# A change to a kernel

A Trainium2 kernel in raw Bass. Each change is traced through the code before it is run; then its result is given, and at the end why.

## The inputs

From the reference program:

~~~python
D_MODEL = 1024
BATCH = 1
SEQ = 512
DEPTH = 2
HEAD_DIM = 64
MOBA_HEADS = 8
SB_HEADS = 8
MOBA_WIDTH = MOBA_HEADS * HEAD_DIM
SB_WIDTH = SB_HEADS * HEAD_DIM
ATTN_IN = 3 * (MOBA_WIDTH + SB_WIDTH)
ATTN_OUT = MOBA_WIDTH + SB_WIDTH
MOBA_BLOCK = 256
MOBA_TOPK = 3
MOBA_Q_CHUNK = 32
SB_Q_BLOCK = 128
ROPE_THETA = 500000.0
ROPE_DIMS = HEAD_DIM // 4
GDN_HEADS = 8
GDN_HEAD_DIM = 128
GDN_WIDTH = GDN_HEADS * GDN_HEAD_DIM
GDN_IN = 4 * GDN_WIDTH + 2 * GDN_HEADS
GDN_CONV = 4
GDN_CHUNK = 64
FFN_HIDDEN = -(-8 * D_MODEL // (3 * 256)) * 256
N_EVEN = (DEPTH + 1) // 2
N_ODD = DEPTH // 2
EPS = 1e-6
GRID_W = 64
CTX_LEN = 256
N_GROUPS = 4
GROUP_W = D_MODEL // N_GROUPS
A_HEADS = GROUP_W // HEAD_DIM
A_KV_HEADS = A_HEADS // 2
A_WINDOW = 128
BLK = 128
CONV_CH = GROUP_W
CONV_K = 31
C_HEADS = GROUP_W // HEAD_DIM
C_QK_DIM = HEAD_DIM // 2
C_V_DIM = HEAD_DIM
D_HEADS = GROUP_W // HEAD_DIM
NA_KH = 8
NA_KW = 16
FFN_HIDDEN_2 = -(-8 * D_MODEL // (3 * 256)) * 256
def setup_inputs(seed=0):
    out = dict(first_inputs(seed))
    for name, value in second_inputs(seed + 1).items():
        if name != "x":
            out[name + "_2"] = value
    return out
def setup_inputs(seed=0):
    import zlib
    import numpy as np
    out = dict(_drawn_inputs(seed))
    spreads = {}
    factors = {'norm_mix_g': 2.925,
     'gdn_norm_g': 5.172,
     'attn_sink_2': 8.0,
     'conv_b_2': 8.0,
     'conv_ln_g_2': 3.568,
     'conv_ln_b_2': 21.39,
     'diff_lq1_2': 8.0,
     'diff_lk1_2': 8.0,
     'diff_lq2_2': 8.0,
     'diff_lk2_2': 8.0,
     'diff_subln_g_2': 4.237,
     'na_rpb_2': 44.154,
     'norm_ffn_g': 3.169}
    for name, (base, spread) in spreads.items():
        noise = np.random.default_rng([zlib.crc32(name.encode()), seed]).standard_normal(out[name].shape)
        drawn = base * np.exp(spread * noise) if base else spread * noise
        out[name] = jnp.asarray(drawn.astype(out[name].dtype))
    for name, factor in factors.items():
        out[name] = (out[name] * factor).astype(out[name].dtype)
    return out
~~~

## The kernel

This version passes the check below. Parts that the changes do not touch are left out, as marked.

~~~python
from contextlib import ExitStack
import numpy as np
import concourse.bass as bass
from concourse import mybir
F32 = mybir.dt.float32
F32R = mybir.dt.float32r
I32 = mybir.dt.int32
ALU = mybir.AluOpType
ACT = mybir.ActivationFunctionType
AX_X = mybir.AxisListType.X
P = 128
D = 1024
# ... lines 13 to 16 left out
NT = T // P
# ... lines 18 to 28 left out
GH = 8
# ... lines 30 to 75 left out
def build_program(nc, w_tiles, d_tiles, xT, ctxT, positions, consts, params, rope_tables, bias_tables, outT):
# ... lines 77 to 87 left out
    with ctx:
# ... lines 89 to 101 left out
        SM = sb("SM", [P, 64])
# ... lines 103 to 105 left out
        with ExitStack() as mixer:
            def part(name, shape, dt=F32):
                return mixer.enter_context(nc.sbuf_tensor(name, shape, dt))
            BIG = part("BIG", [P, 32 * T])
            WORK = part("WORK", [P, 9216])
# ... lines 111 to 144 left out
        PS = ctx.enter_context(nc.psum_tensor("PS", [P, 4096], F32))
# ... lines 146 to 167 left out
        def sig(name):
            if name not in scratch:
                scratch[name] = sem(name)
            return scratch[name]
# ... lines 172 to 178 left out
        def over_tiles(eng, n, body, chain=None):
# ... lines 180 to 195 left out
        def over_pairs(eng, n, first, second, chain=None, steps=0):
# ... lines 197 to 246 left out
        def act_copy_tiles(act, name, dst, segs, n, first=0, chunks=2, nb=None, scale=1.0):
# ... lines 248 to 251 left out
            def body(t, u, i):
                act.wait_ge(tile_done, t + (g0 + 1))
                buf = (u + first) % nb
                act.activation(dst[:, bass.ds((t + first) * 2, chunks), 0:width],
                               PS[:, buf * W:buf * W + W].rearrange("p (j c) -> p j c", j=2)[:, 0:chunks, 0:width],
                               ACT.Copy, scale=scale).then_inc(evac_done, 1)
# ... lines 258 to 270 left out
        def act_token_tiles(act, name, dst, tokens, n, first, cols=256, nb=4, col0=0):
# ... lines 272 to 274 left out
            for t in range(n):
                act.wait_ge(tile_done, g0 + t + 1)
                o = (first + t) % nb * W
                act.activation(dst[:, :, col0 + t * 256:col0 + t * 256 + cols],
                               PS[:, o:o + A * 256].rearrange("p (a c) -> p a c", a=A)[:, :, 0:cols],
                               ACT.Copy).then_inc(evac_done, 1)
# ... lines 281 to 298 left out
        def round_tile(act, name, u, i, m, used=None):
# ... lines 300 to 305 left out
            act.activation(W_HI[:, b, 0:w], ring[:, g % SLOTS, 0:w], ACT.Copy).then_inc(sig("tile_rounded"), 1)
# ... lines 307 to 345 left out
        def pe_three(pe, o, w, hi, lo, x_hi, x_lo, n, wait=None):
# ... lines 347 to 353 left out
        def pe_three_pair(pe, o, w, cols, hi, lo, x_hi, x_lo, n, wait=None):
# ... lines 355 to 416 left out
        def act_out(act, name, segs, chain):
# ... lines 418 to 422 left out
            for x in range(PIECES):
                round_piece(act, name, x, heads_order(name)[2 * x] // 2)
                for k in heads_order(name)[2 * x:2 * x + 2]:
# ... lines 426 to 429 left out
                    act.activation(O_HI[:, k, 0:width], H[:, k, 0:width], ACT.Copy).then_inc(sig("heads_rounded"), 1)
# ... lines 431 to 448 left out
        def round_piece(act, name, n, x):
# ... lines 450 to 454 left out
            act.activation(W_HI[:, b, c], ring[:, g % SLOTS, c], ACT.Copy).then_inc(
# ... lines 456 to 519 left out
        def act_up(act, name, w):
            g0, e0 = G0[name], E0[name]
            apart = 2 if side(name) else 1
            def body(m, u, i):
# ... lines 524 to 529 left out
                act.activation(HID_HI[:, bass.ds(m, 1), 0:w], HIDDEN[:, v:v + 1, 0:w], ACT.Copy).then_inc(sig("hidden_rounded"), 1)
# ... lines 531 to 683 left out
        def act_rstd(act, o, c0, w, chain):
# ... lines 685 to 687 left out
            act.activation(r, r, ACT.Exp, scale=-0.5).then_inc(sig("norm_rstd"), 1)
# ... lines 689 to 695 left out
        def act_split_chunk(act, normed, w, shift, k, hi=H_HI, bufs=DC):
            act.wait_ge(sig("split_norm_scaled"), base("act", "split_norm_scaled", 1) + 1)
            act.activation(hi[:, k, 0:w], normed[:, k % bufs, 0:w], ACT.Identity, bias=shift[:, k:k + 1]).then_inc(
# ... lines 699 to 727 left out
        def dve_ada_tile(dve, layer, name, n, u, i, buf, chain, apart=4):
# ... lines 729 to 809 left out
        def act_sines(act, chain):
# ... lines 811 to 813 left out
            act.activation(SIN1, SIN1, ACT.Copy, scale=const("sign")).then_inc(sig("angles_done"), 1)
            act.preload_act_table_set("natural_log_exp_and_others")
        def act_attn_in(act, chain):
            g0 = G0["attn_in"]
            def features(m, v, i):
                next_own(act, "attn_in", round_tile, m, 2 * v, i)
                act.wait_ge(tile_done, i * 4 + (g0 + 2 * v + 1))
                act.activation(QK1[:, bass.ds(m * 2, 2), :],
                               PS[:, v * 1024:(v + 1) * 1024].rearrange("p (j c) -> p j c", j=2),
                               ACT.Copy).then_inc(evac_done, 1)
            over_pairs(act, 8, features, lambda m, v, i: None)
            for m in range(8, 12):
# ... lines 826 to 834 left out
                act.activation(V1[:, :, (m - 8) * 256:(m - 7) * 256],
                               PS[:, (m % 2) * 1024:(m % 2 + 1) * 1024].rearrange("p (a c) -> p a c", a=NT),
                               ACT.Copy).then_inc(evac_done, 1)
# ... lines 838 to 853 left out
        def dve_ada_end(dve, layer, name, chain, tiles=ADA):
            mod = MOD[:, layer % 2, :, :]
            dve.wait_ge(tile_done, G0[name] + COUNT[name])
            bias = par("ada_b").rearrange("p (l n) -> p l n", l=4)[:, layer, :]
# ... lines 858 to 883 left out
        def act_block_norm(act, chain):
# ... lines 885 to 892 left out
            act.activation(r, r, ACT.Exp, scale=-0.5).then_inc(sig("norm_rstd"), 1)
# ... lines 894 to 967 left out
        def pair_banks(tasks):
            bank, last = {}, {}
# ... lines 970 to 1012 left out
        def pe_pairs(pe, tasks):
# ... lines 1014 to 1024 left out
            bank, last_item = pair_banks(tasks)
# ... lines 1026 to 1128 left out
        def dve_pairs(dve, tasks, chain):
            step, q_item, biased, masked, added, steps = pair_table(tasks)
            outs = valued(tasks)
            bank, _ = pair_banks(tasks)
# ... lines 1133 to 1184 left out
            def scores(p, x):
# ... lines 1186 to 1192 left out
                for u in range(2):
                    dve.wait_ge(sig("pair_scores_ready"), b_s + 2 * g + u + 1)
                    a = bank_at(bank["scores", p, x], u)
                    dve.tensor_tensor(weight_tile(tasks, g, u), PS[:, a:a + T], s["bias"](u), ALU.add).then_inc(sig("pair_scores_biased"), 1)
# ... lines 1197 to 1211 left out
            for kind, p, x in pair_order(tasks):
                if kind == "maxima":
                    maxima(p, x)
                elif kind == "rows":
                    rows(p)
                elif kind == "scores":
                    scores(p, x)
                elif kind == "heads":
# ... lines 1220 to 1229 left out
        def act_pairs(act, tasks, chain):
            step, q_item, biased, masked, added, steps = pair_table(tasks)
            outs = valued(tasks)
            bank, _ = pair_banks(tasks)
# ... lines 1234 to 1240 left out
            def scores(p, x):
# ... lines 1242 to 1245 left out
                for u, unit in enumerate(task["units"]):
                    tile = weight_tile(tasks, g, u)
                    if s["bias"] is not None:
                        act.wait_ge(sig("pair_scores_biased"), b_b + 2 * biased[p, x] + u + 1)
                        act.activation(tile, tile, ACT.Exp).then_inc(sig("pair_exps_ready"), 1)
# ... lines 1251 to 1254 left out
                    a = bank_at(bank["scores", p, x], u)
                    src = PS[:, a + lo:a + hi]
                    if s["parts"][0][0] is None:
                        act.activation(tile[0:1, lo:hi], src[0:1, :], ACT.Exp, bias=unit["sink"][0:1, :]).then_inc(
                            sig("pair_exps_ready"), 1)
                    else:
                        act.activation(tile[:, lo:hi], src, ACT.Exp, scale=task["scale"]).then_inc(sig("pair_exps_ready"), 1)
            def totals(p):
# ... lines 1263 to 1266 left out
                a = bank_at(bank["totals", p, 0], 0)
                act.activation(SCALES[:, 0:w], PS[:, a:a + w], ACT.Ln).then_inc(sig("pair_totals_read"), 1)
                chain(act.activation(SM[:, 46:47], SM[:, 1:2], ACT.Copy))
                act.activation(SCALES[:, 0:w], SCALES[:, 0:w], ACT.Exp, scale=-1.0).then_inc(sig("pair_scales_ready"), 1)
            act.preload_act_table_set("natural_log_exp_and_others")
            act.activation(MINUS[:, :], const("negones"), ACT.Copy).then_inc(sig("pair_minus_ready"), 1)
            if tasks[0]["output"] == "attn_out":
                round_group(act, tasks, 0)
            for kind, p, x in pair_order(tasks):
                if kind == "scores":
                    scores(p, x)
                elif kind == "totals":
                    totals(p)
                elif kind == "maxima" and x == 0:
# ... lines 1281 to 1286 left out
        def pool_pairs(pool, tasks):
# ... lines 1288 to 1307 left out
            for p, x in steps:
# ... lines 1309 to 1322 left out
                for u in range(2):
# ... lines 1324 to 1326 left out
                    elif (p, x - 1) in masked and (p, x - 1) not in added:
# ... lines 1328 to 1333 left out
        def plain_step(c, q0, q1, masks=(), bias=None):
            return dict(parts=[(c, q0, q1, q0)], masks=masks, bias=bias)
        def main_task(units, scale, q_steps, steps, out, kinds=2, minus=None, weights_at=None):
# ... lines 1337 to 1340 left out
        def context_task(units, scale, out, minus=None):
            parts = [(4, 0, TC, 0), (5, 0, TC, TC)]
            steps = [dict(parts=parts, masks=(), bias=None)]
            if units[0]["sink"] is not None:
                steps.append(dict(parts=[(None, 0, TC, 0)], masks=(), bias=None))
# ... lines 1346 to 1368 left out
        def dve_angles(dve, chain, dst, ahead):
# ... lines 1370 to 1373 left out
            chain(dve.scalar_tensor_tensor(out=dst, in0=TMP1, scalar=-PI_A, in1=TURNS, op0=ALU.mult, op1=ALU.add))
            chain(dve.scalar_tensor_tensor(out=dst, in0=TMP1, scalar=-PI_B, in1=dst, op0=ALU.mult, op1=ALU.add))
            chain(dve.scalar_tensor_tensor(out=dst, in0=TMP1, scalar=-PI_C, in1=dst, op0=ALU.mult, op1=ALU.add))
            if ahead:
                chain(dve.tensor_scalar(dst, dst, np.pi / 2, None, ALU.add))
            dve.tensor_scalar(dst, dst, 3.1415925, -3.1415925, ALU.min, ALU.max).then_inc(sig("angles_ready"), 1)
# ... lines 1380 to 1448 left out
        def act_stick(act, chain):
            def softplus(h):
# ... lines 1451 to 1455 left out
                chain(act.activation(L, L, ACT.Exp, scale=-1.0))
                act.activation(L, L, ACT.Ln, bias=SM[:, 1:2]).then_inc(sig("log_ready"), 1)
            def weights(h):
# ... lines 1459 to 1462 left out
                act.activation(SW[h % 2], PS[:, a:a + SBW], ACT.Exp).then_inc(sig("sticks_read"), 1)
            def copy(h):
                off = (h % 2) * 64
                act.wait_ge(sig("stick_heads_ready"), h + 1)
                act.activation(H[off:off + 64, 4 + h // 2, 0:T], PS[off:off + 64, 3072:3072 + T],
                               ACT.Copy).then_inc(sig("stick_heads_copied"), 1)
# ... lines 1469 to 1509 left out
        GQ = BIG[:, 0:32 * T].rearrange("p (k t) -> p k t", k=32)
# ... lines 1511 to 1514 left out
        HF = H[:, :, :].rearrange("p k t -> p (k t)")
        KTOK = HF[:, 0:8 * T].rearrange("p (h c d) -> p h c d", h=GH, c=NT)
        VTOK = BIG[:, 16 * T:24 * T].rearrange("p (h c d) -> p h c d", h=GH, c=NT)
# ... lines 1518 to 1520 left out
        GRAW, BETA, GCUM, NCOEF, EG, EKD, EGL, GTMP = [gate_vec(n) for n in range(8)]
# ... lines 1522 to 1525 left out
        SEL = lambda v, c, h: v[:, c * GH + h:c * GH + h + 1]
# ... lines 1527 to 1529 left out
        def round_halves(act, t, u, i):
            g = G0["gdn_in"] + u
            for j in range(2):
# ... lines 1533 to 1541 left out
                act.activation(U_HI[:, j, :].rearrange("p (k c) -> p k c", k=DC), half_tile(g % SLOTS, j),
                               ACT.Copy).then_inc(sig("half_rounded"), 1)
        def round_half(act, p, j):
# ... lines 1545 to 1550 left out
            act.activation(U_HI[:, j, :].rearrange("p (k c) -> p k c", k=DC), half_tile(g % SLOTS, j),
                           ACT.Copy).then_inc(sig("half_rounded"), 1)
# ... lines 1553 to 1562 left out
        def blk(v, c):
            return v[:, c * P:(c + 1) * P]
        def by_chunk(v):
            return v.rearrange("p (c x) -> p c x", c=NT)
        LOWER = GQ[:, 24:32, :]
# ... lines 1568 to 1573 left out
        def pe_gdn_in(pe):
# ... lines 1575 to 1588 left out
            def system(h):
# ... lines 1590 to 1593 left out
                for c in range(NT):
                    mm = pe.matmul(blk(SPREAD, c), SEL(GCUM, c, h).to_broadcast([P, P]), ident, start=True, stop=True)
# ... lines 1596 to 1599 left out
                k = lambda c: GQ[:, 8 + h, c * P:(c + 1) * P]
                for c in range(NT):
                    mm = pe.matmul(blk(products_bank(h), c), k(c), k(c), start=True, stop=True)
# ... lines 1603 to 1628 left out
        def act_gdn_in(act, chain):
            g0 = G0["gdn_in"]
            act.drain().then_inc(sig("conv_silu"), 2)
            def silu(n):
                act.wait_ge(sig("convolved"), n + 9)
                c = gdn_chunk(CONVOLVED[n])
                act.activation(GQ[:, c:c + 2, :], CONV_OUT[n % 2].rearrange("p (j c) -> p j c", j=2),
                               ACT.Silu).then_inc(sig("conv_silu"), 1)
            def decay(h):
                act.wait_ge(sig("gsums_spread"), h + 1)
                for c in range(NT):
                    ins = act.activation(blk(LOWER[:, h, :], c), blk(SPREAD, c), ACT.Relu, bias=SEL(MINUS_GCUM, c, h))
                ins.then_inc(sig("gaps_ready"), 1)
                act.wait_ge(sig("gaps_ready"), h + 1)
                act.activation(LOWER[:, h, :], LOWER[:, h, :], ACT.Exp, scale=-1.0).then_inc(sig("decay_ready"), 1)
            for p in range(17):
# ... lines 1645 to 1652 left out
                if p == 4:
                    act.activation(GATES, src[:, 0, :], ACT.Copy).then_inc(evac_done, 1)
# ... lines 1655 to 1657 left out
                elif p < 13:
                    n = CONVOLVED.index(p)
                    act.wait_ge(sig("convolved"), n + 7)
                    act.activation(CONV_IN[n % 2][:, :, 3:3 + T], src, ACT.Copy).then_inc(evac_done, 1)
# ... lines 1662 to 1667 left out
                if p == 5:
                    act.wait_ge(sig("gates_turned"), 1)
                    act.activation(AB, PS[:, 3584:4096].rearrange("p (c n) -> p c n", c=NT)[:, :, 0:2 * GH],
                                   ACT.Copy).then_inc(sig("ab_copied"), 1)
                if p == 6:
# ... lines 1673 to 1675 left out
                    chain(act.activation(GTMP, GTMP, ACT.Exp, scale=-1.0))
                    chain(act.activation(GTMP, GTMP, ACT.Ln, bias=SM[:, 1:2]))
                    act.activation(BETA.rearrange("p (c n) -> p c n", c=NT), AB[:, :, GH:2 * GH], ACT.Exp, scale=-1.0)
                    act.activation(SM[:, 24:32], par("alog"), ACT.Exp).then_inc(sig("gate_parts"), 1)
                if 5 <= p < 9:
                    act.wait_ge(sig("l2_summed"), p - 4)
                    act.activation(ROOTS, ROOTS, ACT.Ln, bias=SM[:, 0:1]).then_inc(sig("l2_log"), 1)
                    act.wait_ge(sig("l2_log"), p - 4)
                    act.activation(ROOTS, ROOTS, ACT.Exp, scale=-0.5).then_inc(sig("l2_rstd"), 1)
                if p == 8:
                    act.wait_ge(sig("gcum_ready"), 1)
                    act.activation(EG, GCUM, ACT.Exp)
                    act.activation(EKD, GTMP, ACT.Exp)
                    act.activation(EGL, GSUMS[:, 32:64], ACT.Exp).then_inc(sig("gate_exps"), 1)
                if 9 <= p < 13:
                    decay(2 * (p - 9) + 1)
        def pool_gdn_in(pool):
# ... lines 1693 to 1697 left out
            for p in range(17):
                if 5 <= p < 9:
# ... lines 1700 to 1704 left out
                    for n in range(2):
                        k = GQ[:, 8 + 2 * x + n, :]
# ... lines 1707 to 1715 left out
        def dve_gdn_in(dve, chain):
# ... lines 1717 to 1721 left out
            def convolve(p):
# ... lines 1723 to 1726 left out
                for tap in range(4):
                    for j in range(2):
                        y, x = y2[:, j:j + 1, :], CONV_IN[n % 2][:, j:j + 1, tap:tap + T]
                        by = w[:, tap, gdn_chunk(p) + j:gdn_chunk(p) + j + 1]
                        if tap == 0:
                            ins = dve.tensor_scalar(y, x, by, None, ALU.mult)
                        else:
                            ins = dve.scalar_tensor_tensor(out=y, in0=x, scalar=by, in1=y, op0=ALU.mult, op1=ALU.add)
# ... lines 1735 to 1738 left out
            def scaled(x):
                dve.wait_ge(sig("l2_rstd"), x + 1)
                for n in range(2):
                    k = GQ[:, 8 + 2 * x + n, :]
                    dve.tensor_tensor(k, k, ROOTS[:, n * T:(n + 1) * T], ALU.mult).then_inc(sig("l2_scaled"), 1)
            def lower(h):
                dve.wait_ge(sig("products_ready"), h + 1)
                dve.wait_ge(sig("decay_masked"), h + 1)
                for c in range(NT):
                    v = blk(LOWER[:, h, :], c)
                    ins = dve.scalar_tensor_tensor(out=v, in0=blk(products_bank(h), c), scalar=SEL(BETA, c, h), in1=v,
                                                   op0=ALU.mult, op1=ALU.mult)
                ins.then_inc(sig("lower_ready"), 1)
            for p in range(13):
# ... lines 1753 to 1761 left out
                if p == 6:
# ... lines 1763 to 1765 left out
                    for c in range(NT):
                        ins = dve.scalar_tensor_tensor(out=GRAW[:, c * GH:(c + 1) * GH], in0=GTMP[:, c * GH:(c + 1) * GH],
                                                       scalar=-1.0, in1=SM[:, 24:32], op0=ALU.mult, op1=ALU.mult)
                    ins.then_inc(sig("graw_ready"), 1)
                    chain(dve.tensor_scalar(BETA, BETA, 1.0, None, ALU.add))
                    chain(dve.reciprocal(BETA, BETA))
                if 5 <= p < 9:
                    scaled(p - 5)
# ... lines 1774 to 1782 left out
            dve.scalar_tensor_tensor(out=NCOEF, in0=EG, scalar=-1.0, in1=BETA, op0=ALU.mult, op1=ALU.mult)
        XT_ROWS = ring[:, 2:4, :].rearrange("p s x -> p (s x)")
        INV_ROWS = WORK[:, 8 * T:16 * T]
        LOWER_ROWS = BIG[:, 24 * T:32 * T]
        XT = [XT_ROWS[:, n * T:(n + 1) * T] for n in range(GH)]
        INV_T = INV_ROWS.rearrange("p (h x) -> p h x", h=GH)
        AT = [ring[:, n // 4, n % 4 * T:(n % 4 + 1) * T] for n in range(GH)]
        COLUMNS, SOLVED = SPARE[:, 0:1024], ACC[:, :, :, :].rearrange("p n v c -> p (n v c)")
        TAKEN, RANK_ONE = PS[:, 2048:3072], PS[:, 3072:3328]
        HALVES = [SOLVED[:, n * T:(n + 1) * T] for n in range(2)] + [END[:, 0:T]]
        PRODUCTS = [VNEW, QEXP]
        QUARTERS = [COLUMNS[0:64, n * 256:(n + 1) * 256] for n in range(2)]
        SIDE = 32
        def bank(n):
            return PS[:, n * 512:n * 512 + T]
# ... lines 1798 to 1816 stand in the diff
                mm.then_inc(sig("tokens_turned"), 1)
            def attention(h):
                if h == 0:
                    pe.wait_ge(sig("squares_solved"), 1)
                if h >= 2:
                    pe.wait_ge(sig("gaps_ready"), 8 + h - 1)
                    pe.wait_ge(sig("qk_copied"), h - 1)
                for c in range(NT):
                    mm = pe.matmul(blk(bank(4 + h % 2 * 2), c), SEL(GCUM, c, h).to_broadcast([P, P]), ident, start=True, stop=True)
                mm.then_inc(sig("gsums_spread"), 1)
                pe.wait_ge(sig("q_scaled"), h + 1)
                for c in range(NT):
                    mm = pe.matmul(blk(bank(5 + h % 2 * 2), c), GQ[:, 8 + h, c * P:(c + 1) * P], GQ[:, h, c * P:(c + 1) * P],
                                   start=True, stop=True)
                mm.then_inc(sig("products_ready"), 1)
            for h in range(GH):
                roots(h)
                tokens(h)
            for h in range(GH):
                attention(h)
            for n in range(8, 16):
# ... lines 1838 to 1844 stand in the diff
                if h >= 2:
                    pe.wait_ge(sig("half_copied"), h - 1)
                for c in range(NT):
                    mm = pe.matmul(blk(bank(h % 2), c), blk(LOWER[:, h, :], c), blk(XT[h], c), start=True, stop=True)
                mm.then_inc(sig("half_product"), 1)
# ... lines 1850 to 1857 stand in the diff
                for c in range(NT):
                    pe.matmul(blk(bank(2 + h % 2), c), blk(INV_T[:, h, :], c), blk(HALVES[h % 3], c), start=True, stop=True)
                for c in range(NT):
                    mm = pe.matmul(blk(bank(4 + h % 2), c), blk(HALVES[h % 3], c), blk(INV_T[:, h, :], c), start=True, stop=True)
                mm.then_inc(sig("half_update"), 1)
            def first_quarter(h):
                pe.wait_ge(sig("half_solved"), h + 1)
                if h:
# ... lines 1866 to 1871 left out
            def second_quarter(h):
# ... lines 1873 to 1875 left out
                for c in range(NT):
                    o = 3584 + (h % 2) * 256 + c * 64
                    mm = pe.matmul(PS[0:64, o:o + 64], INV_T[0:64, h, c * P:c * P + 64], QUARTERS[h % 2][:, c * 64:(c + 1) * 64],
# ... lines 1879 to 1883 left out
                if 0 <= t - 1 < GH:
                    second_half(t - 1)
                if 0 <= t - 3 < GH:
                    first_quarter(t - 3)
                if 0 <= t - 4 < GH:
                    second_quarter(t - 4)
        Q_SQUARES = [WORK[:, 16 * T:17 * T], WORK[:, 17 * T:18 * T]]
        def act_gdn_inverse(act):
# ... lines 1892 to 1900 stand in the diff
                for c in range(NT):
                    ins = act.activation(blk(AT[h], c), blk(bank(4 + h % 2 * 2), c), ACT.Relu, bias=SEL(GCUM, c, h), scale=-1.0)
                ins.then_inc(sig("gaps_ready"), 1)
                act.wait_ge(sig("gaps_ready"), 8 + h + 1)
                act.activation(AT[h], AT[h], ACT.Exp, scale=-1.0).then_inc(sig("decay_ready"), 1)
                act.wait_ge(sig("products_ready"), 8 + h + 1)
# ... lines 1907 to 1917 stand in the diff
                    act.wait_ge(sig("halves_cleared"), 3)
                if h >= 3:
                    act.wait_ge(sig("half_update"), h - 2)
                to, src = by_chunk(HALVES[h % 3]), by_chunk(bank(h % 2))
                act.activation(to[:, :, 0:64], src[:, :, 0:64], ACT.Copy)
                act.activation(to[64:P, :, 64:P], src[64:P, :, 64:P], ACT.Copy).then_inc(sig("half_copied"), 1)
            def quarter(h):
# ... lines 1925 to 1928 left out
                act.activation(QUARTERS[h % 2], PS[0:64, o:o + 256], ACT.Copy).then_inc(sig("quarter_copied"), 1)
            def corner(h):
                act.wait_ge(sig("quarter_update"), h + 1)
                o = 3584 + (h % 2) * 256
                act.activation(by_chunk(XT[h])[0:64, :, 64:P], by_chunk(PS[0:64, o:o + 256]), ACT.Copy,
                               scale=-1.0).then_inc(sig("inverse_ready"), 1)
            for t in range(GH + 4):
                if t < GH:
                    half(t)
                if 0 <= t - 3 < GH:
                    quarter(t - 3)
# ... lines 1940 to 1957 stand in the diff
                pool.wait_ge(sig("squares_cleared"), b + 1)
            for h in range(GH):
                pool.wait_ge(sig("decay_ready"), 8 + h + 1)
                to = by_chunk(AT[h])
                pool.affine_select(out=to, in_=to, compare_op=ALU.is_ge, fill=0.0, base=0,
                                   pattern=[[0, NT], [1, P]], channel_multiplier=-1).then_inc(sig("attn_masked"), 1)
                pool.wait_ge(sig("attn_masked"), h + 1)
                pool.wait_ge(sig("qk_copied"), h + 1)
                pool.tensor_tensor(AT[h], AT[h], PRODUCTS[h % 2], ALU.mult).then_inc(sig("attn_ready"), 1)
# ... lines 1967 to 1988 left out
                ins = dve.tensor_tensor(row[:, j + 1:SIDE, 0:j], row[:, j + 1:SIDE, 0:j], own, ALU.subtract)
                if j < SIDE - 2:
                    chain(ins)
            ins.then_inc(sig("squares_solved"), 1)
        def dve_gdn_inverse(dve, chain):
            row = SOLVED.rearrange("p (i c) -> p i c", i=SIDE)
            def copied(n):
                h = n % 8
                dve.wait_ge(sig("tokens_turned"), n + 1)
                dst, by = (VTOK, BETA) if n < 8 else (KTOK, EKD)
                for c in range(NT):
# ... lines 2000 to 2010 stand in the diff
                r = slice(b * SIDE, (b + 1) * SIDE)
                ins = dve.transpose(square(XT_ROWS, b).rearrange("p n x -> p x n"), row[r, :, :])
            ins.then_inc(sig("x_placed"), 1)
            for b in range(4):
                r = slice(b * SIDE, (b + 1) * SIDE)
                ins = dve.transpose(square(INV_ROWS, b).rearrange("p n x -> p x n"), row[r, :, :].rearrange("p i c -> p c i"))
            ins.then_inc(sig("inv_placed"), 1)
            dve.wait_ge(sig("x_placed"), 1)
            dve.wait_ge(sig("inv_placed"), 1)
            for n in range(8, 16, 2):
                copied(n)
            for h in range(GH):
                dve.wait_ge(sig("half_update"), h + 1)
                dve.tensor_tensor(XT[h], XT[h], bank(2 + h % 2), ALU.subtract)
                dve.tensor_tensor(INV_T[:, h, :], INV_T[:, h, :], bank(4 + h % 2), ALU.subtract).then_inc(sig("half_solved"), 1)
# ... lines 2026 to 2034 left out
        def pe_scan(pe):
            kT = lambda h, c: GQ[:, 8 + h, c * P:(c + 1) * P]
            qT = lambda h, c: GQ[:, h, c * P:(c + 1) * P]
            for c in range(NT):
# ... lines 2039 to 2046 left out
                for g in GRP:
                    if c:
                        pe.wait_ge(sig("rhs_ready"), 2 * c - 1 + g)
                    for h in range(4):
                        rhs = hs(RHS[g], h) if c else VTOK[:, 4 * g + h, c, :]
                        mm = pe.matmul(sbank(g, 0, h), blk(XT[4 * g + h], c), rhs, start=True, stop=True)
                    mm.then_inc(sig("vnew_ready"), 1)
                for g in GRP:
                    pe.wait_ge(sig("vnew_copied"), 2 * c + 1 + g)
                    if c < NT - 1:
                        for h in range(4):
                            mm = pe.matmul(sbank(g, 2, h), KTOK[:, 4 * g + h, c, :], hs(VNEWS[g], h), start=True, stop=True)
                        mm.then_inc(sig("state_sums"), 1)
                for g in GRP:
                    if c:
                        pe.wait_ge(sig("out_stored"), 2 * c - 1 + g)
                    for h in range(4):
                        mm = pe.matmul(sbank(g, 3, h), blk(AT[4 * g + h], c), hs(VNEWS[g], h), start=True, stop=True)
                    mm.then_inc(sig("out_ready"), 1)
        def dve_scan(dve):
            for c in range(NT):
                if c:
                    for g in GRP:
                        dve.wait_ge(sig("from_state"), 2 * c - 1 + g)
                        for h in range(4):
                            ins = dve.scalar_tensor_tensor(out=hs(RHS[g], h), in0=sbank(g, 0, h), scalar=SEL(NCOEF, c, 4 * g + h),
                                                           in1=VTOK[:, 4 * g + h, c, :], op0=ALU.mult, op1=ALU.add)
                        ins.then_inc(sig("rhs_ready"), 1)
                if c < NT - 1:
                    for g in GRP:
# ... lines 2077 to 2079 left out
                        for h in range(4):
                            if c:
                                ins = dve.scalar_tensor_tensor(out=STATES[g][:, h, :], in0=STATES[g][:, h, :],
                                                               scalar=SEL(EGL, c, 4 * g + h), in1=sbank(g, 2, h),
# ... lines 2084 to 2087 left out
                for g in GRP:
                    dve.wait_ge(sig("out_ready"), 2 * c + 1 + g)
                    out = VTOK[:, 4 * g:4 * g + 4, c, :]
# ... lines 2091 to 2102 left out
        def pool_scan(pool):
            for h in range(GH):
                pool.tensor_copy(GQ[:, 24 + h, :], GATE[:, h, :]).then_inc(sig("gates_moved"), 1)
        def act_scan(act):
            for c in range(NT):
                if c:
                    for g in GRP:
                        act.wait_ge(sig("from_state"), 2 * c - 1 + g)
                        act.wait_ge(sig("out_stored"), 2 * c - 1 + g)
                        for h in range(4):
                            ins = act.activation(hs(QEXPS[g], h), sbank(g, 1, h), ACT.Copy, scale=SEL(EG, c, 4 * g + h))
                        ins.then_inc(sig("q_state_scaled"), 1)
                for g in GRP:
# ... lines 2116 to 2118 left out
                    act.activation(VNEWS[g], sbank(g, 0), ACT.Copy).then_inc(sig("vnew_copied"), 1)
                for g in GRP:
# ... lines 2121 to 2123 left out
                    act.activation(OSQ[g].rearrange("p (h e) -> p h e", h=4), VTOK[:, 4 * g:4 * g + 4, c, :],
                                   ACT.Square).then_inc(sig("out_squared"), 1)
        O_RSTD = SM[:, 8:40]
        def act_gdn_out(act, chain):
            chain(act.activation(O_RSTD, O_RSTD, ACT.Ln, scale=1.0 / P, bias=SM[:, 0:1]))
            act.activation(O_RSTD, O_RSTD, ACT.Exp, scale=-0.5).then_inc(sig("o_rstd"), 1)
        def dve_gdn_out(dve):
            dve.wait_ge(sig("o_rstd"), 1)
            dve.wait_ge(sig("gates_moved"), GH)
            def normed(h):
                for c in range(NT):
                    ins = dve.tensor_scalar(VTOK[:, h, c, :], VTOK[:, h, c, :], O_RSTD[:, h * NT + c:h * NT + c + 1], None, ALU.mult)
                ins.then_inc(sig("o_normed"), 1)
            normed(0)
            for h in range(GH):
# ... lines 2139 to 2141 left out
                dve.scalar_tensor_tensor(out=H[:, h, 0:T], in0=PS[:, 2048 + (h % 2) * 512:2560 + (h % 2) * 512], scalar=par("gnorm"),
                                         in1=GQ[:, 24 + h, :], op0=ALU.mult, op1=ALU.mult).then_inc(sig("gated"), 1)
        def pe_gdn_out(pe):
            for h in range(GH):
# ... lines 2146 to 2148 left out
                for c in range(NT):
                    mm = pe.transpose(PS[:, 2048 + (h % 2) * 512 + c * P:2048 + (h % 2) * 512 + (c + 1) * P], VTOK[:, h, c, :], ident)
# ... lines 2151 to 2173 left out
        def round_in(act, layer, i, done):
# ... lines 2175 to 2186 left out
            act.activation(U_HI[:, i % 2, :].rearrange("p (k c) -> p k c", k=DC), half_source(layer, t, j),
                           ACT.Copy).then_inc(sig("in_rounded"), 1)
# ... lines 2189 to 2240 left out
        def pe_beside_values(pe, layer):
# ... lines 2242 to 2252 left out
            def swap(n):
                if n == 0:
                    pe.wait_ge(sig("centered"), b_c + 1)
                elif n == 2:
# ... lines 2257 to 2260 left out
            def step(q):
# ... lines 2262 to 2265 left out
                elif q in (3, 4):
                    swap(q - 3)
                elif q == 6:
# ... lines 2269 to 2271 left out
                elif q in (8, 9, 10, 11, 12):
                    swap(q - 6)
                elif q == 14:
# ... lines 2275 to 2280 left out
        def act_in(act, layer, chain):
# ... lines 2282 to 2287 left out
            for t in range(10):
# ... lines 2289 to 2293 left out
                if t == 9:
# ... lines 2295 to 2299 left out
                    for n, a in enumerate((slice(0, NT), slice(NT, TA // P))):
                        w = (a.stop - a.start) * P
                        ins = act.activation(V2[:, a, 512:640], PS[:, spare_bank(layer, n):spare_bank(layer, n) + w].rearrange(
                            "p (a c) -> p a c", c=P), ACT.Copy)
# ... lines 2304 to 2308 left out
                if t < 8:
                    w = sum(x for _, x in in_segs(layer, t))
                    src = PS[:, o:o + 2048].rearrange("p (j c) -> p j c", j=2)[:, :, 0:w]
                    if t == 0:
                        act.activation(UB[:, :, 0:w], src, ACT.Copy).then_inc(evac_done, 1)
                    elif t == 1:
                        act.activation(GE[:, :, 0:w], src, ACT.Sigmoid).then_inc(evac_done, 1)
                    elif t == 7:
                        act.activation(Q2[:, KA, :], src[:, 0, :], ACT.Copy)
                        act.activation(VA_ROWS, src[:, 1, :], ACT.Copy).then_inc(evac_done, 1)
                    else:
                        act.activation(Q2[:, 2 * t - 4:2 * t - 2, 0:w], src, ACT.Copy,
                                       scale=0.125 if t in (2, 5) else 1.0).then_inc(evac_done, 1)
                else:
                    if t == 8:
                        act.wait_ge(sig("glu_made"), glu + 1)
                    act.activation(V2[:, :, (t - 8) * 256:(t - 7) * 256],
                                   PS[:, o:o + 6 * 256].rearrange("p (a c) -> p a c", a=6), ACT.Copy).then_inc(evac_done, 1)
# ... lines 2327 to 2363 left out
        def act_conv_rstd(act, layer, chain):
# ... lines 2365 to 2372 left out
            for y0, o, w, at in y_banks(layer):
                ins = act.activation(YR[:, o:o + w], PS[:, at:at + w], ACT.Ln, scale=1.0 / 256, bias=SM[:, 0:1])
            chain(ins)
            w = T if layer == LAST else TA
            act.activation(YR[:, 0:w], YR[:, 0:w], ACT.Exp, scale=-0.5).then_inc(sig("y_rstd"), 1)
            act_lambda(act)
            act.activation(SM[:, 45:46], SM[:, 1:2], ACT.Silu)
        def act_conv_silu(act, layer):
# ... lines 2381 to 2385 left out
            for j in range(2):
                ins = act.activation(YC[:, j, 0:w], YC[:, j, 0:w], ACT.Silu, scale=g[:, layer - 2, j:j + 1],
                                     bias=be[:, layer - 2, j:j + 1])
            ins.then_inc(sig("y_gated"), 1)
            act.preload_act_table_set("natural_log_exp_and_others")
        def dve_conv_norm(dve, layer, chain):
# ... lines 2392 to 2397 left out
            chain(dve.memset(SM[:, 42:43], 0.0))
            dve.tensor_reduce(SM[:, 40:42], LTMP, AX_X, ALU.add).then_inc(sig("lam_sums"), 1)
# ... lines 2400 to 2415 left out
            chain(dve.tensor_tensor(SM[:, 42:43], SM[:, 41:42], SM[:, 40:41], ALU.subtract))
            dve.tensor_scalar(SM[:, 42:43], SM[:, 42:43], -lambda_init(l), None, ALU.add)
# ... lines 2418 to 2423 left out
        def lambda_init(l):
            return 0.8 - 0.6 * float(np.exp(-0.3 * l))
        def act_lambda(act):
            b = base("act", "lam_sums", 1)
            act.wait_ge(sig("lam_sums"), b + 1)
            act.activation(SM[:, 40:42], SM[:, 40:42], ACT.Exp).then_inc(sig("lam_exps"), 1)
        SLOTN = SLOT_ROWS
        BT_FLAT, BT_TURNED_FLAT = WORK[:, 6 * TA:6 * TA + 4 * SLOTN * 64], WORK[:, 1024:1024 + 4 * 7 * P]
        BT = BT_FLAT.rearrange("p (h s c) -> p h s c", h=4, s=SLOTN)
# ... lines 2433 to 2437 left out
        def mixer_tasks(layer):
# ... lines 2439 to 2467 left out
            for heads in ((0, 3), (1, 2)):
                q_steps, steps = [], [plain_step(4, 0, T), plain_step(5, 0, T), dict(parts=[(None, 0, T, 0)], masks=(), bias=None)]
# ... lines 2470 to 2481 left out
            for n in range(2):
                q_steps, steps = [], []
                for i in range(NT):
                    bias = lambda u, i=i, n=n: BT[:, 2 * n + u, 6 - 2 * i:14 - 2 * i, :].rearrange("p s c -> p (s c)")
                    q_steps.append(dict(products=[(i, 0, T, 0)], reads=[(0, 1, T, 0, i, bias)]))
                    turned = lambda u, i=i, n=n: BT_TURNED[:, 2 * n + u, (3 - i) * P:(7 - i) * P]
                    steps.append(plain_step(i, 0, T, bias=turned))
# ... lines 2489 to 2493 left out
            for n in range(2):
                for m in range(2):
                    q_steps = [dict(products=[(i, 0, T, 0)], reads=[(0, 1, T, 0, i, None)]) for i in range(NT)]
                    steps = [plain_step(c, 0, T) for c in range(6)]
                    both([diff_unit(2 * n + u, m) for u in range(2)], 32 ** -0.5, q_steps + context_steps(), steps,
                         [(slice(0, P), H[:, 4 + n, :])], 4 + n, [(slice(0, P), q_w, Q2[:, QC + n, :], Q2[:, KC + n, :])],
                         minus=SM[:, 42:43] if m else None)
# ... lines 2501 to 2516 left out
        def act_sub_rstd(act, w, chain):
            b = base("act", "heads_summed", 2)
            for n in range(2):
                act.wait_ge(sig("heads_summed"), b + n + 1)
                R = SUB_RSTD[n][:, 0:w]
                chain(act.activation(R, PS[:, 2048 + n * 1024:2048 + n * 1024 + w], ACT.Ln, scale=1.0 / 64, bias=SM[:, 0:1]))
                act.activation(R, R, ACT.Exp, scale=-0.5).then_inc(sig("heads_rstd"), 1)
        def dve_sub_norm(dve, layer, w):
            b = base("dve", "heads_rstd", 2)
            for n in range(2):
                dve.wait_ge(sig("heads_rstd"), b + n + 1)
                dve.scalar_tensor_tensor(out=H[:, 4 + n, 0:w], in0=H[:, 4 + n, 0:w], scalar=SM[:, 43:44],
# ... lines 2529 to 2596 left out
        def _(pe):
            ph = Phase()
            for layer in range(4):
# ... lines 2600 to 2609 left out
                elif layer == 1:
# ... lines 2611 to 2933 left out
~~~

## The check

Each version is built for the chip and then run in the instruction-level simulator with its race detector on. The run must end, and the outputs must be finite and agree with the reference within bounds. A version can fail by a data race, a semaphore race, a deadlock, NaN or inf, wrong values, a read of memory that it has not written, or a refusal by the build. The simulator fills memory that was never written with NaN and refuses most reads of bytes that still belong to an earlier tile. The race detector takes semaphore waits and drains, with what follows from them, as order. Queue order serves between TensorE's matmuls and transposes, except in the row-tile case below; on another engine it does not order a compute instruction's write after an earlier compute instruction's read, whatever the distance. It also counts as data races, when nothing orders them, two engines on one PSUM bank and 32-partition quadrant, reads included; two matmuls from different row tiles of one tiling mode into one bank and quadrant; and two Pool instructions in which different Q7 cores both read or both write the same 16 partitions, the cores being counted from each operand's start partition. A wait on an engine's compute instruction covers its earlier compute instructions. Most reads of SBUF or PSUM bytes last written under another tensor's name are refused, padding included.

## Change 1, to the kernel above

~~~diff
--- before.py
+++ after.py
@@ -1798,19 +1798,28 @@
         def square(v, b):
             r = slice(b * SIDE, (b + 1) * SIDE)
             return v[r, :].rearrange("p (n x) -> p n x", x=P)[:, :, r]
+        COPIED_BY_ACT = (2, 5, 9, 11, 13, 15)
+        def copy_no(n):
+            return sum(m < n and (m in COPIED_BY_ACT) == (n in COPIED_BY_ACT) for m in range(n))
+        def act_tokens(act, n):
+            h = n % 8
+            act.wait_ge(sig("tokens_turned"), n + 1)
+            dst, by = (VTOK, BETA) if n < 8 else (KTOK, EKD)
+            for c in range(NT):
+                ins = act.activation(dst[:, h, c, :], blk(token_bank(n), c), ACT.Copy, scale=SEL(by, c, h))
+            ins.then_inc(sig("tokens_copied_act"), 1)
         def token_bank(n):
             return bank(2 + n % 2)
         def pe_gdn_inverse(pe):
             def roots(h):
                 pe.wait_ge(sig("l2_squared"), 8 + h + 1)
                 if h >= 2:
-                    pe.wait_ge(sig("l2_log"), 4 + h - 1)
+                    pe.wait_ge(sig("q_scaled"), h - 1)
                 pe.matmul(bank(h % 2), ones, Q_SQUARES[h % 2], start=True, stop=True).then_inc(sig("l2_summed"), 1)
             def tokens(n):
-                if n >= 10 and n % 2:
-                    pe.wait_ge(sig("odd_keys_copied"), n // 2 - 4)
-                elif n >= 2:
-                    pe.wait_ge(sig("tokens_copied"), n - 1 if n < 10 else 4 + n // 2)
+                if n >= 2:
+                    by_act = n - 2 in COPIED_BY_ACT
+                    pe.wait_ge(sig("tokens_copied_act" if by_act else "tokens_copied"), copy_no(n - 2) + 1)
                 chunk = 16 + n if n < 8 else n
                 for c in range(NT):
                     mm = pe.transpose(blk(token_bank(n), c), GQ[:, chunk, c * P:(c + 1) * P], ident)
@@ -1838,7 +1847,6 @@
                 tokens(n)
             def first_half(h):
                 if h == 0:
-                    pe.wait_ge(sig("l2_log"), 4 + GH)
                     pe.wait_ge(sig("qk_copied"), 8)
                     pe.wait_ge(sig("squares_cleared"), 4)
                     pe.wait_ge(sig("x_placed"), 1)
@@ -1850,8 +1858,8 @@
             def second_half(h):
                 pe.wait_ge(sig("half_copied"), h + 1)
                 if h == 0:
-                    pe.wait_ge(sig("tokens_copied"), 12)
-                    pe.wait_ge(sig("odd_keys_copied"), 4)
+                    pe.wait_ge(sig("tokens_copied"), 16 - len(COPIED_BY_ACT))
+                    pe.wait_ge(sig("tokens_copied_act"), len(COPIED_BY_ACT))
                     pe.wait_ge(sig("inv_placed"), 1)
                 if h >= 2:
                     pe.wait_ge(sig("half_solved"), h - 1)
@@ -1892,9 +1900,11 @@
             act.preload_act_table_set("natural_log_exp_and_others")
             for h in range(GH):
                 act.wait_ge(sig("l2_summed"), 4 + h + 1)
-                act.activation(AT[h], bank(h % 2), ACT.Ln, scale=float(P), bias=SM[:, 2:3]).then_inc(sig("l2_log"), 1)
+                act.activation(bank(h % 2), bank(h % 2), ACT.Ln, scale=float(P), bias=SM[:, 2:3]).then_inc(sig("l2_log"), 1)
                 act.wait_ge(sig("l2_log"), 4 + h + 1)
-                act.activation(AT[h], AT[h], ACT.Exp, scale=-0.5).then_inc(sig("l2_rstd"), 1)
+                act.activation(bank(h % 2), bank(h % 2), ACT.Exp, scale=-0.5).then_inc(sig("l2_rstd"), 1)
+                if h in COPIED_BY_ACT:
+                    act_tokens(act, h)
             for h in range(GH):
                 act.wait_ge(sig("gsums_spread"), 8 + h + 1)
                 act.wait_ge(sig("q_scaled"), h + 1)
@@ -1907,11 +1917,9 @@
                 if h >= 2:
                     act.wait_ge(sig("attn_ready"), h - 1)
                 act.activation(PRODUCTS[h % 2], bank(5 + h % 2 * 2), ACT.Copy).then_inc(sig("qk_copied"), 1)
-            for n in range(9, 16, 2):
-                act.wait_ge(sig("tokens_turned"), n + 1)
-                for c in range(NT):
-                    ins = act.activation(KTOK[:, n - 8, c, :], blk(token_bank(n), c), ACT.Copy, scale=SEL(EKD, c, n - 8))
-                ins.then_inc(sig("odd_keys_copied"), 1)
+            for n in range(8, 16):
+                if n in COPIED_BY_ACT:
+                    act_tokens(act, n)
             def half(h):
                 act.wait_ge(sig("half_product"), h + 1)
                 if h == 0:
@@ -1940,18 +1948,11 @@
                 if 0 <= t - 4 < GH:
                     corner(t - 4)
         def pool_gdn_inverse(pool):
-            def scaled(h):
-                pool.wait_ge(sig("l2_rstd"), 4 + h + 1)
-                pool.tensor_tensor(GQ[:, h, :], GQ[:, h, :], AT[h], ALU.mult).then_inc(sig("q_scaled"), 1)
             for h in range(GH):
                 if h >= 2:
                     pool.wait_ge(sig("l2_summed"), 4 + h - 1)
                 pool.tensor_tensor(Q_SQUARES[h % 2], GQ[:, h, :], GQ[:, h, :], ALU.mult).then_inc(sig("l2_squared"), 1)
-                if h >= 2:
-                    scaled(h - 2)
-            scaled(6)
-            scaled(7)
-            pool.wait_ge(sig("q_scaled"), 8)
+                pool.memset(INV_T[:, h, :], 0.0).then_inc(sig("inv_cleared"), 1)
             pool.wait_ge(sig("squares_taken"), 1)
             for b in range(4):
                 pool.memset(square(LOWER_ROWS, b), 0.0).then_inc(sig("squares_cleared"), 1)
@@ -2000,11 +2001,11 @@
                     ins = dve.tensor_scalar(dst[:, h, c, :], blk(token_bank(n), c), SEL(by, c, h), None, ALU.mult)
                 ins.then_inc(sig("tokens_copied"), 1)
             for n in range(8):
-                copied(n)
-                if n < 4:
-                    ins = dve.memset(INV_ROWS[:, n * 1024:(n + 1) * 1024], 0.0)
-                if n == 3:
-                    chain(ins)
+                if n not in COPIED_BY_ACT:
+                    copied(n)
+                dve.wait_ge(sig("l2_rstd"), 4 + n + 1)
+                dve.tensor_tensor(GQ[:, n, :], GQ[:, n, :], bank(n % 2), ALU.mult).then_inc(sig("q_scaled"), 1)
+            dve.wait_ge(sig("inv_cleared"), GH)
             dve.wait_ge(sig("squares_solved"), 1)
             dve.wait_ge(sig("x_cleared"), 1)
             for b in range(4):
~~~

### Trace

1. Hunks in order.
- H1: adds `COPIED_BY_ACT`, `copy_no`, `act_tokens` (ScalarE copies token banks 2/3, increments `tokens_copied_act`). `roots` waits on `q_scaled` h-1 in place of `l2_log`. `tokens` waits on the copier of n-2.
- H2: `first_half(0)` loses the wait `l2_log >= 4+GH`.
- H3: `second_half(0)` waits `tokens_copied >= 10`, `tokens_copied_act >= 6`.
- H4: Ln and Exp run in place in `bank(h % 2)` and no longer write `AT[h]`; ScalarE copies tokens 2 and 5.
- H5: odd keys go through `act_tokens`.
- H6: Pool drops `scaled` and `wait_ge(q_scaled, 8)`, and clears `INV_T[:, h, :]` (`inv_cleared`).
- H7: VectorE skips copies 2 and 5, multiplies `GQ[:, n, :]` by `bank(n % 2)`, drops its memsets, waits `inv_cleared >= 8`.

2. Copy counts. ScalarE order is 2, 5, 9, 11, 13, 15, with `copy_no` 0 to 5. VectorE order is 0, 1, 3, 4, 6, 7, 8, 10, 12, 14, with `copy_no` 0 to 9.
- `tokens(2)` waits `tokens_copied` 1; `tokens(3)` waits 2; `tokens(4)` waits act 1; `tokens(5)` waits 3 (token 3).
- `tokens(7)` waits act 2 (token 5); `tokens(8)` waits 5 (token 6); `tokens(10)` waits 7 (token 8).
- `tokens(11)` waits act 3; `tokens(15)` waits act 5 (token 13).
Each semaphore has a single incrementing engine, and totals 10 and 6 match H3.

3. Banks 2 and 3. Token n lies in bank 2 + n%2 and has one reader. `tokens(n+2)` waits for that reader, and the next reader waits `tokens_turned >= n+3`. Token 2 on ScalarE and token 4 on VectorE share bank 2 but are chained through `tokens(4)`. `second_half(0)` rewrites these banks only after both totals.

4. Banks 0 and 1. The chain for head h is matmul (`l2_summed` 5+h), Ln, wait `l2_log`, Exp (`l2_rstd` 5+h), VectorE multiply (`q_scaled` h+1). `roots(h+2)` waits `q_scaled >= h+1`, which is exactly that multiply. For h=2 the wait is 1; for h=7 it is 6, the read of head 5 in bank 1. The offset 4 agrees with four increments for `5 <= p < 9` in `act_gdn_in`. The ScalarE write is fp32 into PSUM, and the VectorE multiply has one PSUM input; the Trainium skill, "PSUM — Partial Sum Buffer", allows both. `roots` and `first_half` use `start=True`, so the written-bits do not matter.

5. The wait removed in H2. Does `first_half(0)` overwrite bank 0 or 1 under a reader? `attention(7)` holds `pe.wait_ge(sig("q_scaled"), 8)` earlier on the TensorE queue, and that is the last access to banks 0 and 1, after Ln and Exp of head 7. The removed wait is implied.

6. `GQ[:, n, :]`. Pool reads it for the square (`l2_squared`), `roots(n)` waits for that, and the VectorE write follows through `l2_summed` and `l2_rstd`. `attention(h)` reads it after `q_scaled` h+1. Both hazards have a semaphore path.

7. `VTOK` overwrites `BIG[:, 16*T:24*T]`; head h is GQ chunk 16+h, which `tokens(h)` reads. `act_tokens` waits `tokens_turned >= n+1` first, which orders the write after the transposes. `BETA` is finished by VectorE in the preceding phase, `EKD` by ScalarE; the phase lines (2611 to 2933) are left out. In `pe_scan`, reads of `VTOK` follow the H3 waits on the same TensorE queue, and `dve_scan` follows `from_state` from TensorE.

8. Deadlock in the first loop. TensorE: `roots(0)`, `tokens(0)`, `roots(1)`, `tokens(1)`, then `roots(2)` needs `q_scaled` 1. VectorE supplies it after `copied(0)` and `l2_rstd` 5, both reachable. For h=2, ScalarE does Ln, Exp, then waits `tokens_turned` 3; `tokens(2)` needs only copy 0. `roots(3)` needs `q_scaled` 2, `roots(4)` needs `q_scaled` 3, which needs only `l2_rstd` 7. `tokens(4)` needs act 1, already issued. For h=5 to 7 the pattern repeats. Pool needs `l2_summed >= 4+h-1`, from `roots(h-2)`. Every wait points at an earlier head or at an earlier step of the same head.

9. Deadlock later. `attention(0)` needs `squares_solved` and `q_scaled` 1. VectorE waits `inv_cleared` 8, which Pool reaches once `roots(5)` has run. `tokens(8)` and `tokens(9)` need copies 6 and 7 (counts 5 and 6), done in the first VectorE loop. `tokens(10)` needs `copied(8)`, after `x_placed` and `inv_placed`, as in the old wait of 9. No cycle forms here either.

10. Pool memset of `INV_T`. `INV_ROWS = WORK[:, 8*T:16*T]` and `Q_SQUARES` lie at 16T to 18T, so the neighbouring square and memset touch disjoint bytes; 18 × 512 = 9216 fits `WORK`. The eight memsets cover disjoint columns over 128 partitions from partition 0, so each Q7 core keeps its own 16 partitions. Eight heads of T cover the same 4096 columns as the old four memsets of 1024. The VectorE transposes into `square(INV_ROWS, b)` follow `wait_ge(inv_cleared, GH)`. What remains is an earlier user of these bytes. The old memsets ran on VectorE after `tokens_turned`; the first new one runs at the start of `pool_gdn_inverse`. The earlier tenants of `WORK` and the phase boundary are left out. No printed line of the inverse phase uses these columns before the transposes.

11. Pool loses `wait_ge(q_scaled, 8)`. What did it order?
- The `square(LOWER_ROWS, b)` memsets write `BIG[:, 24*T:32*T]`, not chunks 0 to 7, and keep `wait_ge(squares_taken, 1)` and their chained `squares_cleared` waits. Each stays on its own 32 partitions.
- The `affine_select` on `AT[h]` once followed Pool's own read of `AT[h]`; that read is gone, and the select waits `decay_ready` 8+h+1.
- A memset of `INV_T` and the first square memset are neighbours on different tensors, one from partition 0 over all 128, the other from partition 0 over 32, so core and partition agree. For b=1 the start is partition 32 while the eighth `INV_T` memset has no Pool-side wait. That memset writes `WORK`, the other writes `BIG`, so no bytes are shared. The wait on `squares_cleared` 1 covers Pool's earlier instructions, so the b=1 memset is ordered after it in any case.

12. `AT[h]`. Its first write is now the Relu, by four blocks covering all T columns, before the Exp reads it after `gaps_ready`. That Relu follows `gsums_spread`, which follows `squares_solved` and all of `roots`/`tokens`, later than the old first write. Nothing reads `AT` unwritten.

13. VectorE neighbours. `copied(n)` writes `VTOK` chunk 16+n from bank 2 or 3; the multiply writes chunk n from bank 0 or 1. They share no bytes. While ScalarE works in bank (n+1)%2, VectorE reads bank n%2; ScalarE returns to bank n%2 only after `roots(n+2)`. The values are unchanged: the same Ln and Exp in fp32, the same product and the same scales.

14. Weighing. Counts agree, every PSUM bank passes between engines through a semaphore, and no cycle appears. The riskiest printed access is the VectorE read of `bank(n % 2)` against the next matmul, closed by `pe.wait_ge(sig("q_scaled"), h - 1)` and, at the end, by the `q_scaled` 8 wait in `attention(7)`. The open point is the earlier clearing of `INV_T` by Pool, where earlier users of `WORK` are not printed. On the printed lines the version is expected to pass.

Verdict before the run: it passes the check (chance of passing: 73 in 100).

### Result

The version passed the check.

## Why change 1 passed

A near version failed with a data race:

~~~text
PsumBankConflict: PSUM bank conflict (core 0): Activation READ(PS) and the earlier DVE READ(PS) both use PSUM bank 2, partitions 0-31, and nothing orders them: the earlier instruction is DVE instruction #870 and engine Activation is only synchronized with DVE instructions through #801.
[cut]
~~~

From that version to this one (the hunks that bear on the fault; 2 others are left out):

~~~diff
--- before.py
+++ after.py
@@ -1799,4 +1799,14 @@
             r = slice(b * SIDE, (b + 1) * SIDE)
             return v[r, :].rearrange("p (n x) -> p n x", x=P)[:, :, r]
+        COPIED_BY_ACT = (2, 5, 9, 11, 13, 15)
+        def copy_no(n):
+            return sum(m < n and (m in COPIED_BY_ACT) == (n in COPIED_BY_ACT) for m in range(n))
+        def act_tokens(act, n):
+            h = n % 8
+            act.wait_ge(sig("tokens_turned"), n + 1)
+            dst, by = (VTOK, BETA) if n < 8 else (KTOK, EKD)
+            for c in range(NT):
+                ins = act.activation(dst[:, h, c, :], blk(token_bank(n), c), ACT.Copy, scale=SEL(by, c, h))
+            ins.then_inc(sig("tokens_copied_act"), 1)
         def token_bank(n):
             return bank(2 + n % 2)
@@ -1808,10 +1818,7 @@
                 pe.matmul(bank(h % 2), ones, Q_SQUARES[h % 2], start=True, stop=True).then_inc(sig("l2_summed"), 1)
             def tokens(n):
-                if n >= 10 and n % 2:
-                    pe.wait_ge(sig("odd_keys_copied"), n // 2 - 4)
-                elif n >= 2:
-                    pe.wait_ge(sig("tokens_copied"), n - 1 if n < 10 else 4 + n // 2)
-                    if n < 10:
-                        pe.wait_ge(sig("last_tokens_copied"), n - 1)
+                if n >= 2:
+                    by_act = n - 2 in COPIED_BY_ACT
+                    pe.wait_ge(sig("tokens_copied_act" if by_act else "tokens_copied"), copy_no(n - 2) + 1)
                 chunk = 16 + n if n < 8 else n
                 for c in range(NT):
@@ -1897,7 +1904,6 @@
                 act.wait_ge(sig("l2_log"), 4 + h + 1)
                 act.activation(bank(h % 2), bank(h % 2), ACT.Exp, scale=-0.5).then_inc(sig("l2_rstd"), 1)
-                act.wait_ge(sig("tokens_turned"), h + 1)
-                act.activation(VTOK[:, h, NT - 1, :], blk(token_bank(h), NT - 1), ACT.Copy, scale=SEL(BETA, NT - 1, h)).then_inc(
-                    sig("last_tokens_copied"), 1)
+                if h in COPIED_BY_ACT:
+                    act_tokens(act, h)
             for h in range(GH):
                 act.wait_ge(sig("gsums_spread"), 8 + h + 1)
@@ -1994,9 +1998,10 @@
                 dve.wait_ge(sig("tokens_turned"), n + 1)
                 dst, by = (VTOK, BETA) if n < 8 else (KTOK, EKD)
-                for c in range(NT - 1 if n < 8 else NT):
+                for c in range(NT):
                     ins = dve.tensor_scalar(dst[:, h, c, :], blk(token_bank(n), c), SEL(by, c, h), None, ALU.mult)
                 ins.then_inc(sig("tokens_copied"), 1)
             for n in range(8):
-                copied(n)
+                if n not in COPIED_BY_ACT:
+                    copied(n)
                 dve.wait_ge(sig("l2_rstd"), 4 + n + 1)
                 dve.tensor_tensor(GQ[:, n, :], GQ[:, n, :], bank(n % 2), ALU.mult).then_inc(sig("q_scaled"), 1)
~~~

The change gives each token one copier: ScalarE for `COPIED_BY_ACT = (2, 5, 9, 11, 13, 15)`, VectorE for the other ten. The deciding rule comes from the check and from the Trainium skill, "PSUM — Partial Sum Buffer": two engines may not use one bank and quadrant unordered, even two reads of disjoint columns.

In the near version VectorE read blocks `range(NT - 1 if n < 8 else NT)` of `token_bank(n)` while ScalarE read `blk(token_bank(h), NT - 1)`. Both waited on `tokens_turned` for the same token and neither on the other's read. The message shows this: an Activation read and an earlier DVE read of bank 2, partitions 0-31, ScalarE synchronized with DVE through #801 and not #870. Bank 2 is `bank(2 + n % 2)` for even n; there `tokens(n)`, for n below 10, waited on both `tokens_copied` and `last_tokens_copied` before refilling the bank, which orders reads of different tokens, so the unordered pair is the two copies of one even token; the message does not say which token.

Here `if n not in COPIED_BY_ACT: copied(n)` keeps VectorE out of ScalarE's tokens. The bank changes engines through TensorE: `tokens(n)` waits `copy_no(n - 2) + 1` on the semaphore of whichever engine copied n - 2, and the next reader waits `tokens_turned >= n + 1`. For bank 2: VectorE copies token 0, `tokens(2)` waits `tokens_copied` 1, ScalarE copies token 2, `tokens(4)` waits `tokens_copied_act` 1. The passing kernel also had one reader per token. On the chip: not run.

The trace in hindsight. Step 3 decided it: each token "has one reader", chained through `tokens(n+2)`; step 2's counts recount correctly, totals 10 and 6. Step 11 is right that the square memsets keep their chained `squares_cleared` waits, but "no bytes are shared" does not close the b=1 case: cores count from the operand's start partition, so cores 0 and 1 write partitions 32 to 63 there while cores 2 and 3 write them in the `INV_T` memset; the wait on `squares_cleared` 1, which the step names last, is what orders the two. Step 12 overstates with "all of `roots`/`tokens`": `attention` follows only `tokens(0)` to `tokens(7)`, and `tokens(8)` to `tokens(15)` come after it. Steps 7 and 10 rested on left-out phase lines (`BETA`, `EKD`, earlier users of `WORK`), step 4 on a left-out source of `l2_summed`. The simulator run found no race on the earlier Pool clearing of `INV_T`, which settles that doubt for the check, not for the chip.

To carry over. When PSUM evacuation is shared between ScalarE and VectorE, check that each filling of a bank has one reading engine per quadrant or that its two readers are ordered, since disjoint columns do not separate two readers, and that the TensorE write reusing the bank is ordered, by semaphore waits or drains and what follows from them, after the engine that read it last.
